# A change to a kernel

A Trainium2 kernel in raw Bass. Each change is traced through the code before it is run; then its result is given, and at the end why.

## The inputs

From the reference program:

~~~python
D_MODEL = 1024
BATCH = 1
SEQ = 256
DEPTH = 2
DEC_BATCH = 8
DEC_SEQ = 1
PAST_LEN = 2048
PAGE_SIZE = 128
LRU_WIDTH = D_MODEL
LRU_HEADS = 16
LRU_BLOCK = LRU_WIDTH // LRU_HEADS
CONV_A_WIDTH = 4
LRU_C = 8.0
SC_WIDTH = D_MODEL
CONV_B_WIDTH = 3
PLE_DIM = 256
D_FF = 3 * D_MODEL
N_EXPERTS = 8
TOP_K = 2
D_FF_EXPERT = 3 * D_MODEL // 2
N_DENSE = (DEPTH + 1) // 2
N_MOE = DEPTH // 2
EPS = 1e-6
IN_COLS = 2 * LRU_WIDTH + 3 * SC_WIDTH + 2 * D_MODEL
SPLIT_IDX = (LRU_WIDTH, 2 * LRU_WIDTH, 2 * LRU_WIDTH + SC_WIDTH,
             2 * LRU_WIDTH + 2 * SC_WIDTH, 2 * LRU_WIDTH + 3 * SC_WIDTH,
             2 * LRU_WIDTH + 3 * SC_WIDTH + D_MODEL)
kernel_name = "hawk_shortconv_parallel_hybrid_step"
~~~

The reference program's inputs, by name, type and shape:

~~~text
x_prompt: float32 [1, 256, 1024]
x_sample: float32 [8, 1, 1024]
state_lru_h: float32 [2, 8, 1024]
state_conv_a: float32 [2, 8, 3, 1024]
state_conv_b: float32 [2, 8, 2, 1024]
p_prompt: float32 [2, 1, 256, 256]
p_sample: float32 [2, 8, 1, 256]
norm_mix: float32 [2, 1024]
w_in: float32 [2, 1024, 7168]
conv_a_w: float32 [2, 4, 1024]
conv_a_b: float32 [2, 1024]
lru_wx: float32 [2, 16, 64, 64]
lru_bx: float32 [2, 1024]
lru_wa: float32 [2, 16, 64, 64]
lru_ba: float32 [2, 1024]
lru_lambda: float32 [2, 1024]
w_a_out: float32 [2, 1024, 1024]
conv_b_w: float32 [2, 3, 1024]
w_b_out: float32 [2, 1024, 1024]
w_o: float32 [2, 1024, 1024]
norm_ffn: float32 [2, 1024]
ffn_w_gu: float32 [1, 1024, 6144]
ffn_w_dn: float32 [1, 3072, 1024]
router: float32 [1, 1024, 8]
moe_w_gu: float32 [1, 8, 1024, 3072]
moe_w_dn: float32 [1, 8, 1536, 1024]
norm_ple: float32 [2, 1024]
w_ple_gate: float32 [2, 1024, 1024]
w_ple_proj: float32 [2, 256, 1024]
final_norm: float32 [1024]
~~~

## The kernel

This version passes the check below. Parts that the changes do not touch are left out, as marked.

~~~python
import math
from contextlib import ExitStack
import concourse.bass as bass
from concourse import mybir
F32 = mybir.dt.float32
F16 = mybir.dt.float16
ALU = mybir.AluOpType
ACT = mybir.ActivationFunctionType
AX = mybir.AxisListType
P = 128
SEQ, NSAMP, D, LAYERS = 256, 8, 1024, 2
T = SEQ + NSAMP
C = D // P
HEADS, HB = 16, 64
PLE, PC = 256, 2
FF, FE, NE = 3072, 1536, 8
EPS = 1e-6
WS, XS = 256.0, 16.0
UNSCALE = 1.0 / (WS * XS)
SLOTS = 4
# ... lines 21 to 27 stand in the diff
N_MIX = [0, MIX_U + (FFN_IT + 3) * SEC + SEC]
N_GU = N_MIX[0] + MIX_U
# ... lines 30 to 35 stand in the diff
A_EXT = 3 + T + 24
B_EXT = 2 + T + 16
def row_table():
    at, out = 0, {}
    for name, n in (("norm_mix", 2), ("conv_a_w", 8), ("conv_a_b", 2), ("lru_bx", 2), ("lru_ba", 2),
                    ("lru_lambda", 2), ("conv_b_w", 6), ("norm_ffn", 2), ("norm_ple", 2), ("final_norm", 1),
                    ("state_lru_h", 16), ("state_conv_a", 48), ("state_conv_b", 32)):
        out[name] = (at, n)
        at += n
# ... lines 45 to 51 stand in the diff
        def sb(name, shape, dt=F32):
            return ctx.enter_context(nc.sbuf_tensor(name, shape, dt))
        def sem(name):
            return ctx.enter_context(nc.semaphore(name))
        raw = sb("raw", [P, SLOTS, UNIT])
        wh = sb("wh", [P, SLOTS, UNIT], F16)
        wl = sb("wl", [P, SLOTS, UNIT], F16)
        h = sb("h", [P, C, T])
        xa = sb("xa", [P, C, A_EXT])
        ub = sb("ub", [P, C, B_EXT])
        ya = sb("ya", [P, C, T])
# ... lines 63 to 66 left out
        xn = sb("xn", [P, 2, C, T], F16)
        ga = sb("ga", [P, 2, C, T], F16)
        gb = sb("gb", [P, 2, C, T], F16)
# ... lines 70 to 72 left out
        ot = sb("ot", [P, 2, 2, T])
        var = sb("var", [P, T])
        std = sb("std", [P, T])
        rstd = sb("rstd", [P, T])
        rtmp = sb("rtmp", [P, T])
        ident = sb("ident", [P, P])
        ones = sb("ones", [P, P])
# ... lines 80 to 89 left out
        smq = sb("smq", [P, C, NSAMP])
        st = sb("st", [P, C, 30])
# ... lines 92 to 97 stand in the diff
        top = sb("top", [P, 3])
        den = sb("den", [P, 3])
        pr = sb("pr", [P, 3, NE])
# ... lines 101 to 105 left out
        hid = w1[:].rearrange("p a c t -> p (a c t)").bitcast(F16).rearrange("p (s c t) -> p s c t", s=2, c=24)
        w1_flat = w1[:].rearrange("p a c t -> p (a c t)")
        vrows = w1_flat[:, 0:D]
# ... lines 109 to 116 stand in the diff
        pair_u, pair_w = pair2[:, 0], pair2[:, 1]
        plew = side[:].rearrange("p a c n -> p (a c n)").rearrange("p (k n) -> p k n", k=PC)
        acc = ctx.enter_context(nc.psum_tensor("acc", [P, 4, 512], F32))
        aux = ctx.enter_context(nc.psum_tensor("aux", [P, 4, 512], F32))
        w_loaded = [sem(f"w_loaded{i}") for i in range(SLOTS)]
        hi_done, lo_done = sem("hi_done"), sem("lo_done")
        unit_mm = sem("unit_mm")
        evac_done = sem("evac_done")
        aux_full, aux_done = sem("aux_full"), sem("aux_done")
        ot_free, pair_free = sem("ot_free"), sem("pair_free")
        dv = sem("dv")
        vec_step, act_step = sem("vec_step"), sem("act_step")
        const_ready = sem("const_ready")
        small_loaded, x_loaded, p_loaded = sem("small_loaded"), sem("x_loaded"), sem("p_loaded")
        side_loaded = sem("side_loaded")
        sq_ready = sem("sq_ready")
        nf_ready, nh_ready, xn_ready = sem("nf_ready"), sem("nh_ready"), sem("xn_ready")
        ua_ready = sem("ua_ready")
# ... lines 135 to 144 stand in the diff
        AX_NORM, AX_GATES, AX_STATES, AX_PLE = [], [], [], []
        at = AX_P
        for l in range(LAYERS):
# ... lines 148 to 150 left out
            AX_NORM.append(AX_STATES[-1] + 1)
# ... lines 152 to 158 stand in the diff
        AX_NORM.append(at + 1)
# ... lines 160 to 162 left out
        def _(sp):
# ... lines 164 to 166 left out
            def load(n, src, slot, k, it=None, step=0):
                cols = src.shape[-1]
                if it is not None:
                    sp.wait_ge(hi_done, it * step + (n - LEAD))
                    sp.wait_ge(lo_done, it * step + (n - LEAD))
                elif n >= SLOTS:
                    sp.wait_ge(hi_done, n - LEAD)
                    sp.wait_ge(lo_done, n - LEAD)
                dst = raw[:, slot, 0:k * cols].rearrange("p (c m) -> p c m", c=k)
                sp.dma_start(dst, src).then_inc(w_loaded[slot], 16)
# ... lines 177 to 209 left out
            dn = a["moe_w_dn"][0].rearrange("e (c p) m -> p e c m", p=P)
            with sp.Fori(0, NE) as e:
                for u in range(MOE_GU):
                    col = (u % 2) * FE + (u // 2) * 256
# ... lines 214 to 221 stand in the diff
            sp.dma_start(o["y_prompt"][0, P:2 * P, :], yrows[:, 1, :]).then_inc(y_out, 16)
            sp.dma_start(o["y_sample"][:, 0, :], yrows[0:NSAMP, 2, :]).then_inc(y_out, 16)
            sp.wait_ge(y_out, 48)
        @block.gpsimd
        def _(pool):
            nc.gpsimd.memset(side[:], 0.0).then_inc(const_ready, 1)
            nc.gpsimd.memset(ident[:], 0.0).then_inc(const_ready, 1)
            nc.gpsimd.memset(ones[:], 1.0).then_inc(const_ready, 1)
            nc.gpsimd.memset(eps[:], EPS).then_inc(const_ready, 1)
            nc.gpsimd.memset(tiny[:], 1e-30).then_inc(const_ready, 1)
            nc.gpsimd.memset(xa[:, :, 0:3], 0.0).then_inc(const_ready, 1)
# ... lines 233 to 243 stand in the diff
                    for k in range(2):
                        at = k * HB
                        pool.dma_start(side[at:at + HB, g, :, at:at + HB], heads[k]).then_inc(side_loaded, 16)
# ... lines 247 to 250 left out
            for l in range(LAYERS):
# ... lines 252 to 254 left out
                for dst, r, n in ((o["conv_a_prompt"][l, 0], 0, 3), (o["conv_a_sample"][l, :, 2, :], 3, NSAMP),
                                  (o["conv_b_prompt"][l, 0], 11, 2), (o["conv_b_sample"][l, :, 1, :], 13, NSAMP),
                                  (o["lru_h_prompt"][l], 21, 1), (o["lru_h_sample"][l], 22, NSAMP)):
                    pool.dma_start(dst, rows[r:r + n, :]).then_inc(rows_out, 16)
# ... lines 259 to 266 stand in the diff
        def _(pe):
            ax = [0]
            def aux_bank():
                i = ax[0]
                ax[0] += 1
                if i >= 4:
                    pe.wait_ge(aux_done, i - 3)
                return aux[:, i % 4, :]
            def unit(n, slot, half, x, k_chunks, cols, x0=0, at=None, it=None, step=0):
                extra = 0 if it is None else it * step
                if it is not None:
                    pe.wait_ge(evac_done, extra + (n - 1))
                    pe.wait_ge(hi_done, extra + (n + 1))
# ... lines 280 to 286 stand in the diff
                tl = wl[:, slot, 0:k_chunks * cols].rearrange("p (c m) -> p c m", c=k_chunks)
                for m in range(cols // P):
                    bank = acc[:, 2 * half + m, 0:T]
# ... lines 290 to 306 left out
            def norm_stats():
                k = norms[0]
                norms[0] += 1
                bank = aux_bank()
                for c in range(C):
                    if c % 2 == 0:
# ... lines 313 to 319 stand in the diff
                for c in range(4):
                    last = nc.tensor.transpose(bank[:, c * P:c * P + N_ROWS], vrows[0:N_ROWS, (4 * g + c) * P:(4 * g + c + 1) * P],
                                               ident[0:N_ROWS, 0:N_ROWS])
                last.then_inc(aux_full, 1)
# ... lines 324 to 375 left out
            ple(0, N_PLE[0])
            mixer(1)
# ... lines 378 to 403 stand in the diff
            for t, (lo, n) in enumerate(((0, P), (P, P), (SEQ, NSAMP))):
                for g in range(2):
                    bank = aux_bank()
# ... lines 407 to 410 left out
        def _(act):
# ... lines 412 to 429 left out
            def aux_bank():
                i = ax[0]
                ax[0] += 1
                act.wait_ge(aux_full, i + 1)
                return aux[:, i % 4, :]
            def hi(n, size=UNIT, it=None, step=0, slot=None):
                s = n % SLOTS if slot is None else slot
                extra = 0 if it is None else it * step
                turn = 16 * (n // SLOTS + 1)
                act.wait_ge(w_loaded[s], turn if it is None else it * (16 * step // SLOTS) + turn)
                if n >= SLOTS:
                    act.wait_ge(unit_mm, (n - LEAD) if it is None else extra + (n - LEAD))
                nc.scalar.activation(wh[:, s, 0:size], raw[:, s, 0:size], ACT.Copy, scale=WS).then_inc(hi_done, 1)
            def psum_ready(n, it=None, step=0):
                act.wait_ge(unit_mm, n + 1 if it is None else it * step + (n + 1))
                return acc[:, 2 * (n % 2):2 * (n % 2) + 2, 0:T]
# ... lines 446 to 462 left out
            def evac(n, dst, func=ACT.Copy, scale=UNSCALE):
                nc.scalar.activation(dst, psum_ready(n), func, scale=scale).then_inc(evac_done, 1)
            def evac_ot(n):
                if ots[0] >= 2:
# ... lines 467 to 473 stand in the diff
                nc.scalar.activation(vec[:, 4 * g:4 * g + 4, 0:N_ROWS],
                                     aux_bank().rearrange("p (c r) -> p c r", c=4)[:, :, 0:N_ROWS],
                                     ACT.Copy).then_inc(aux_done, 1)
# ... lines 477 to 552 left out
            def gate_up(n, u, p, it, step, pairs):
                src = psum_ready(n, it, step)
                s = p % 2
                if u % 2 == 0:
                    act.wait_ge(pair_free, it * pairs + (prs[0] + p + 1))
                    nc.scalar.activation(pair_g[:, s], src, ACT.Copy, scale=UNSCALE)
                    nc.scalar.activation(pair_t[:, s], src, ACT.Tanh, scale=0.5 * UNSCALE).then_inc(evac_done, 1)
                else:
                    nc.scalar.activation(pair_u[:, s], src, ACT.Copy, scale=UNSCALE).then_inc(evac_done, 1)
# ... lines 562 to 573 left out
                    evac_ot(n)
            ple(0, N_PLE[0])
# ... lines 576 to 601 stand in the diff
                for g in range(2):
                    nc.scalar.activation(yrows[0:n, t, g * 512:(g + 1) * 512], aux_bank()[0:n, :],
                                         ACT.Copy).then_inc(aux_done, 1)
        @block.vector
        def _(vec_e):
# ... lines 607 to 610 left out
            def op(ins, s=dv, by=1):
                count[s] = count.get(s, 0) + by
                ins.then_inc(s, by)
                prev[0] = s
            def settle():
                s = prev[0]
                vec_e.wait_ge(s, count[s] if loop[0] is None else loop[0] * loop[1][s] + count[s])
            def lo(n, size=UNIT, it=None, step=0):
                s = n % SLOTS
                vec_e.wait_ge(hi_done, n + 1 if it is None else it * step + (n + 1))
# ... lines 621 to 627 stand in the diff
                vec_e.wait_ge(act_step, act_seen[0])
# ... lines 629 to 632 left out
            def square(i):
                op(V.tensor_tensor(sq[:, 2 * i:2 * i + 2, :], h[:, 2 * i:2 * i + 2, :], h[:, 2 * i:2 * i + 2, :],
                                   ALU.mult), sq_ready)
# ... lines 636 to 856 left out
            def ple(l, n):
                norm(v("norm_ple", l))
                vec_e.wait_ge(aux_done, AX_PLE[l])
                for u in range(SEC):
# ... lines 861 to 868 left out
                    op(V.scalar_tensor_tensor(out=h[:, s, :], in0=ya[:, s, :], scalar=0.5, in1=h[:, s, :],
# ... lines 870 to 889 stand in the diff
                    loop[:] = [it, rates]
                    body(it)
                loop[:] = [None, {}]
                for s, rate in rates.items():
                    assert count[s] - before.get(s, 0) == rate
                    count[s] += rate * (turns - 1)
# ... lines 896 to 905 left out
            for k in range(3):
                for u in range(SEC):
# ... lines 908 to 911 left out
                    if k == 2:
                        square(u)
# ... lines 914 to 919 stand in the diff
            op(V.tensor_tensor(pr[:], lg[:], top[:].unsqueeze(2).to_broadcast([P, 3, NE]), ALU.subtract), vec_step)
            for t in range(3):
# ... lines 922 to 928 left out
                op(V.tensor_tensor(cmp_a[:], cmp_a[:], cmp_b[:], ALU.add))
# ... lines 930 to 936 stand in the diff
            settle()
            op(V.tensor_reduce(den[:], pr[:], AX.X, ALU.add))
            settle()
            op(V.reciprocal(den[:], den[:]))
# ... lines 941 to 967 stand in the diff
        "w_in", "conv_a_w", "conv_a_b", "lru_wx", "lru_bx", "lru_wa", "lru_ba", "lru_lambda", "w_a_out", "conv_b_w",
        "w_b_out", "w_o", "norm_ffn", "ffn_w_gu", "ffn_w_dn", "router", "moe_w_gu", "moe_w_dn", "norm_ple",
# ... lines 970 to 989 left out
~~~

## The check

Each version is built for the chip and then run in the instruction-level simulator with its race detector on. The run must end, and the outputs must be finite and agree with the reference within bounds. A version can fail by a data race, a semaphore race, a deadlock, NaN or inf, wrong values, a read of memory that it has not written, or a refusal by the build. The simulator fills memory that was never written with NaN and refuses most reads of bytes that still belong to an earlier tile. The race detector takes semaphore waits and drains, with what follows from them, as order. Queue order serves between TensorE's matmuls and transposes, except in the row-tile case below; on another engine it does not order a compute instruction's write after an earlier compute instruction's read, whatever the distance. It also counts as data races, when nothing orders them, two engines on one PSUM bank and 32-partition quadrant, reads included; two matmuls from different row tiles of one tiling mode into one bank and quadrant; and two Pool instructions in which different Q7 cores both read or both write the same 16 partitions, the cores being counted from each operand's start partition. A wait on an engine's compute instruction covers its earlier compute instructions. Most reads of SBUF or PSUM bytes last written under another tensor's name are refused, padding included.

## Change 1, to the kernel above

~~~diff
--- before.py
+++ after.py
@@ -21,7 +21,12 @@
 UNIT = 2048
 LEAD = SLOTS - 1
 SEC = 4
-FFN_IT, MOE_GU, MOE_DN = FF // 512, 2 * FE // 256, D // P
+FFN_IT, MOE_GU, MOE_DN = FF // 512, 2 * FE // 256, 8
+EC = FE // P
+DN_K = EC // 4
+CAP = 96
+SPILLS = -(-T // CAP) - 1
+TOK = ((0, P), (P, P), (SEQ, NSAMP))
 MOE_U = MOE_GU + MOE_DN
 IN_SECTIONS = 7
 MIX_U = (IN_SECTIONS + 3) * SEC
@@ -30,6 +35,8 @@
 N_DN = N_GU + FFN_IT * SEC
 N_MOE = N_MIX[1] + MIX_U
 N_PLE = [N_DN + 3 * SEC, N_MOE + NE * MOE_U]
+MOE_EVAC = MOE_GU + 2
+UNCOUNTED = NE * (MOE_U - MOE_EVAC)
 N_END = N_PLE[1] + SEC
 IN_RUNS = [(1, 2, 1), (3, 1, 4), (4, 1, 3), (5, 2, 5)]
 GELU_C = math.sqrt(2.0 / math.pi)
@@ -45,7 +52,7 @@
     return out, at
 ROWS, N_ROWS = row_table()
 def moe_unit_size(u):
-    return UNIT if u % MOE_U < MOE_GU else 12 * P
+    return UNIT if u % MOE_U < MOE_GU else DN_K * 512
 def program(nc, a, o):
     ctx = ExitStack()
     with ctx:
@@ -92,6 +99,17 @@
         rows = sb("rows", [32, D])
         rt = sb("rt", [P, C, NE])
         lg = sb("lg", [P, 3, NE])
+        prs = sb("prs", [P, 3, NE + 1, 2], F16)
+        prs_e = sb("prs_e", [P, 3, 2], F16)
+        iota = sb("iota", [P, CAP])
+        slot_id = sb("slot_id", [P, 1])
+        pos = sb("pos", [P, 3, NE + 1])
+        over = sb("over", [NE, 1])
+        flag = sb("flag", [1, 1], mybir.dt.int32)
+        spare = sb("spare", [1, 1])
+        csr = sb("csr", [P, 2])
+        csl = sb("csl", [P, 1])
+        identh = sb("identh", [P, P], F16)
         cmp_a = sb("cmp_a", [P, NE, NE])
         cmp_b = sb("cmp_b", [P, NE, NE])
         rank = sb("rank", [P, 3, NE])
@@ -109,8 +127,23 @@
         xrows = w1_flat[:, D:D + 3 * D].rearrange("p (t n) -> p t n", t=3)
         prows = w1_flat[:, 4 * D:4 * D + 3 * LAYERS * PLE].rearrange("p (l t n) -> p l t n", l=LAYERS, t=3)
         yrows = w1_flat[:, 0:3 * D].rearrange("p (t n) -> p t n", t=3)
-        cx = w1_flat[:, 0:3 * NE * P].rearrange("p (t e n) -> p t e n", t=3, e=NE)
-        cb = ya
+        w1_half = w1_flat.bitcast(F16)
+        hid_e = w1_half[:, 0:2 * EC * CAP].rearrange("p (s c t) -> p s c t", s=2, c=EC)
+        at = 2 * EC * CAP
+        nt = w1_half[:, at:at + 6 * D].rearrange("p (s t n) -> p s t n", s=2, t=3)
+        at = (at + 6 * D) // 2
+        sel_f = w1_flat[:, at:at + T]
+        xg = ga[:].rearrange("p a c t -> p (a c t)")[:, 0:2 * C * CAP].rearrange("p (s c t) -> p s c t", s=2, c=C)
+        sel = ga[:].rearrange("p a c t -> p (a c t)")[:, 2 * C * CAP:2 * C * CAP + 3 * CAP].rearrange("p (t n) -> p t n", t=3)
+        ye = gb[:].rearrange("p a c t -> p (a c t)")[:, 0:2 * D].rearrange("p (s n) -> p s n", s=2)
+        sel_t = gb[:].rearrange("p a c t -> p (a c t)")[:, 2 * D:2 * D + T]
+        mask_t, cum = var[0:NE, :], rtmp[0:NE, :]
+        pb = ya
+        ow = xa[:].rearrange("p c t -> p (c t)")[:, 0:UNIT]
+        ub_flat = ub[:].rearrange("p c t -> p (c t)")
+        xg_f = ub_flat[:, 0:C * CAP].rearrange("p (c t) -> p c t", c=C)
+        hid_f = ub_flat[:, C * CAP:(C + EC) * CAP].rearrange("p (c t) -> p c t", c=EC)
+        y_f = ub_flat[:, (C + EC) * CAP:(C + EC) * CAP + P]
         pair = sa[:].rearrange("p (k s c) t -> p k s c t", k=2, s=2)
         pair_g, pair_t = pair[:, 0], pair[:, 1]
         pair2 = sg[:].rearrange("p (k s c) t -> p k s c t", k=2, s=2)
@@ -135,10 +168,20 @@
         ga_ready, gb_ready, xm_ready = sem("ga_ready"), sem("gb_ready"), sem("xm_ready")
         st_ready, rows_out = sem("st_ready"), sem("rows_out")
         hid_ready = sem("hid_ready")
-        cx_ready = sem("cx_ready")
+        mask_ready, pos_ready = sem("mask_ready"), sem("pos_ready")
+        sel_ready, selt_ready = sem("sel_ready"), sem("selt_ready")
+        gat_full, gat_done = sem("gat_full"), sem("gat_done")
+        sc_full, sc_done = sem("sc_full"), sem("sc_done")
+        csl_ready = sem("csl_ready")
+        ys_ready = sem("ys_ready")
+        sp_sel, sp_gat, sp_x, sp_csl = sem("sp_sel"), sem("sp_gat"), sem("sp_x"), sem("sp_csl")
+        sp_w, sp_used = sem("sp_w"), sem("sp_used")
+        sp_mm, sp_gu, sp_hid = sem("sp_mm"), sem("sp_gu"), sem("sp_hid")
+        sp_ye, sp_sc, sp_h, sp_pass = sem("sp_ye"), sem("sp_sc"), sem("sp_h"), sem("sp_pass")
         y_out, old_out = sem("y_out"), sem("old_out")
         def v(name, layer=0, k=0):
             return ROWS[name][0] + layer + k
+        N_CONST = 14 + NE
         AX_VEC = 2
         AX_H = AX_VEC + C
         AX_P = AX_H + LAYERS * PC
@@ -152,7 +195,10 @@
             at = AX_NORM[-1]
             if l == 1:
                 AX_LOGITS = at + 1
-                AX_CB = at = AX_LOGITS + NE
+                AX_NT = AX_LOGITS + 6
+                AX_MASK = AX_NT + 1
+                AX_POS = AX_MASK + 1
+                AX_PB = at = AX_POS + NE
             AX_NORM.append(at + 1)
             AX_PLE.append(AX_NORM[-1] + C)
             at = AX_PLE[-1]
@@ -214,8 +260,9 @@
                     load(n0 + u, gu[:, bass.ds(e, 1), :, col:col + 256].rearrange("p e c m -> p (e c) m"),
                          u % SLOTS, C, e, MOE_U)
                 for u in range(MOE_DN):
-                    load(n0 + MOE_GU + u, dn[:, bass.ds(e, 1), :, u * P:(u + 1) * P].rearrange("p e c m -> p (e c) m"),
-                         u % SLOTS, FE // P, e, MOE_U)
+                    half, k = u // 4, u % 4 * DN_K
+                    src = dn[:, bass.ds(e, 1), k:k + DN_K, half * 512:(half + 1) * 512]
+                    load(n0 + MOE_GU + u, src.rearrange("p e c m -> p (e c) m"), u % SLOTS, DN_K, e, MOE_U)
             matrix(a["w_ple_gate"][1], N_PLE[1])
             sp.wait_ge(aux_done, AX_OUT + 6)
             sp.dma_start(o["y_prompt"][0, 0:P, :], yrows[:, 0, :]).then_inc(y_out, 16)
@@ -233,11 +280,19 @@
             nc.gpsimd.memset(ub[:, :, 0:2], 0.0).then_inc(const_ready, 1)
             nc.gpsimd.memset(tri[:], 0.0).then_inc(const_ready, 1)
             nc.gpsimd.memset(lg[:], 0.0).then_inc(const_ready, 1)
-            pool.wait_ge(const_ready, 9)
+            nc.gpsimd.memset(pos[:], -1.0).then_inc(const_ready, 1)
+            nc.gpsimd.memset(prs[:], 0.0).then_inc(const_ready, 1)
+            nc.gpsimd.iota(iota[:], pattern=[[1, CAP]], base=0, channel_multiplier=0,
+                           allow_small_or_imprecise_dtypes=True).then_inc(const_ready, 1)
+            nc.gpsimd.iota(slot_id[:], pattern=[[0, 1]], base=0, channel_multiplier=1,
+                           allow_small_or_imprecise_dtypes=True).then_inc(const_ready, 1)
+            pool.wait_ge(const_ready, 13)
             nc.gpsimd.affine_select(out=ident[:], in_=ident[:], compare_op=ALU.not_equal, fill=1.0, base=0,
                                     pattern=[[-1, P]], channel_multiplier=1).then_inc(const_ready, 1)
             for e in range(1, NE):
                 nc.gpsimd.memset(tri[:, e, 0:e], 1.0).then_inc(const_ready, 1)
+            pool.wait_ge(const_ready, 14)
+            nc.gpsimd.tensor_copy(identh[:], ident[:]).then_inc(const_ready, 1)
             def side_gates(l):
                 for g, w in enumerate((a["lru_wx"], a["lru_wa"])):
                     heads = w[l].rearrange("(c two) i j -> two i c j", two=2)
@@ -259,8 +314,31 @@
                 if l + 1 < LAYERS:
                     pool.wait_ge(aux_full, AX_PLE[l])
                     nc.gpsimd.memset(side[:], 0.0).then_inc(const_ready, 1)
-                    pool.wait_ge(const_ready, 18)
+                    pool.wait_ge(const_ready, N_CONST + 1)
                     side_gates(l + 1)
+            pool.wait_ge(aux_done, AX_POS)
+            spilled = pool.value_load(flag[0:1, 0:1], min_val=0, max_val=1)
+            gu = a["moe_w_gu"][0].rearrange("e (c p) (g j m) -> p e g j c m", p=P, g=2, j=EC)
+            dn = a["moe_w_dn"][0].rearrange("e (c p) (j m) -> p e j c m", p=P, j=C)
+            with pool.If(spilled > 0):
+                with pool.Fori(0, SPILLS) as p:
+                    with pool.Fori(0, NE) as e:
+                        with pool.Fori(0, EC) as j:
+                            pool.wait_ge(sp_used, (p * NE + e) * (EC + C) + (j + 1))
+                            for g in range(2):
+                                src = gu[:, bass.ds(e, 1), g, bass.ds(j, 1), :, :]
+                                pool.dma_start(ow[:, g * 1024:(g + 1) * 1024].rearrange("p (c m) -> p c m", c=C),
+                                               src.rearrange("p e j c m -> p (e j c) m")).then_inc(sp_w, 16)
+                        with pool.Fori(0, C) as j:
+                            pool.wait_ge(sp_used, (p * NE + e) * (EC + C) + (j + (EC + 1)))
+                            src = dn[:, bass.ds(e, 1), bass.ds(j, 1), :, :]
+                            for g in range(2):
+                                c = EC // 2
+                                pool.dma_start(ow[:, g * c * P:(g + 1) * c * P].rearrange("p (c m) -> p c m", c=c),
+                                               src[:, :, :, g * c:(g + 1) * c].rearrange("p e j c m -> p (e j c) m")
+                                               ).then_inc(sp_w, 16)
+            with pool.Else():
+                pool.nop()
             pool.wait_ge(rows_out, 16 * 6 * LAYERS)
             pool.wait_ge(old_out, 32 * LAYERS)
         @block.tensor
@@ -280,7 +358,7 @@
                     pe.wait_ge(lo_done, extra + (n + 1))
                 else:
                     if n >= 2:
-                        pe.wait_ge(evac_done, n - 1)
+                        pe.wait_ge(evac_done, n - 1 - (UNCOUNTED if n >= N_PLE[1] else 0))
                     pe.wait_ge(hi_done, n + 1)
                     pe.wait_ge(lo_done, n + 1)
                 th = wh[:, slot, 0:k_chunks * cols].rearrange("p (c m) -> p c m", c=k_chunks)
@@ -313,7 +391,7 @@
                         pe.wait_ge(sq_ready, 4 * k + c // 2 + 1)
                     last = nc.tensor.matmul(bank[:, 0:T], ones[:], sq[:, c, :], start=(c == 0), stop=(c == C - 1))
                 last.then_inc(aux_full, 1)
-            pe.wait_ge(const_ready, 17)
+            pe.wait_ge(const_ready, N_CONST)
             pe.wait_ge(small_loaded, 16 * (len(ROWS) + 1))
             for g in range(2):
                 bank = aux_bank()
@@ -378,26 +456,145 @@
             norm_stats()
             pe.wait_ge(xn_ready, 4 * 5)
             bank = aux_bank()
-            for t, (lo, n) in enumerate(((0, P), (P, P), (SEQ, NSAMP))):
+            for t, (lo, n) in enumerate(TOK):
                 for c in range(C):
                     last = nc.tensor.matmul(bank[0:n, t * NE:(t + 1) * NE], nf[:, c, lo:lo + n], rt[:, c, :],
                                             start=(c == 0), stop=(c == C - 1))
             last.then_inc(aux_full, 1)
-            pe.wait_ge(cx_ready, 1)
+            for s in range(2):
+                for t, (lo, n) in enumerate(TOK):
+                    bank = aux_bank().bitcast(F16)
+                    for c in range(C):
+                        last = nc.tensor.transpose(bank[0:n, c * P:(c + 1) * P], xn[:, s, c, lo:lo + n], identh[:])
+                    last.then_inc(aux_full, 1)
+            pe.wait_ge(mask_ready, 1)
+            bank = aux_bank()
+            for t, (lo, n) in enumerate(TOK):
+                last = nc.tensor.transpose(bank[0:NE, lo:lo + n], rank[0:n, t, :], ident[0:n, 0:n])
+            last.then_inc(aux_full, 1)
+            pe.wait_ge(pos_ready, 1)
+            bank = aux_bank()
+            for t, (lo, n) in enumerate(TOK):
+                nc.tensor.transpose(bank[0:n, t * NE:(t + 1) * NE], cum[:, lo:lo + n], ident[0:NE, 0:NE])
+            nc.tensor.matmul(bank[0:1, 3 * NE:3 * NE + 1], over[:], ones[0:NE, 0:1], start=True,
+                             stop=True).then_inc(aux_full, 1)
             for e in range(NE):
                 bank = aux_bank()
-                for t, (lo, n) in enumerate(((0, P), (P, P), (SEQ, NSAMP))):
-                    last = nc.tensor.matmul(bank[:, lo:lo + n], cx[0:n, t, e, :], ident[0:n, 0:n], start=True, stop=True)
-                last.then_inc(aux_full, 1)
-            n0 = N_MOE
+                nc.tensor.matmul(bank[0:CAP, 0:T], ident[0:NE, e:e + 1].to_broadcast([NE, CAP]), cum, start=True,
+                                 stop=True).then_inc(aux_full, 1)
+            pe.wait_ge(aux_done, AX_PB)
+            spilled = pe.value_load(flag[0:1, 0:1], min_val=0, max_val=1)
+            with pe.If(spilled > 0):
+                with pe.Fori(0, SPILLS) as p:
+                    with pe.Fori(0, NE) as e:
+                        q = p * NE + e
+                        pe.wait_ge(sp_sel, q + 1)
+                        pe.wait_ge(sp_h, q * C + 1)
+                        for c in range(C):
+                            bank = aux[:, c // 4, (c % 4) * CAP:(c % 4 + 1) * CAP]
+                            for i in range(6):
+                                t, n = i // 2, TOK[i // 2][1]
+                                nc.tensor.matmul(bank, nt[0:n, i % 2, t, c * P:(c + 1) * P], sel[0:n, t, :],
+                                                 start=(i == 0), stop=(i == 5))
+                        for t, (_, n) in enumerate(TOK):
+                            last = nc.tensor.matmul(aux[0:CAP, 2, 0:2], sel[0:n, t, :], prs_e[0:n, t, :],
+                                                    start=(t == 0), stop=(t == 2))
+                        last.then_inc(sp_gat, 1)
+                        pe.wait_ge(sp_x, q + 1)
+                        with pe.Fori(0, EC) as j:
+                            pe.wait_ge(sp_w, (q * (EC + C) + j) * 32 + 32)
+                            pe.wait_ge(sp_gu, q * EC + (j + 1))
+                            for g in range(2):
+                                for k in range(C):
+                                    w = ow[:, g * 1024 + k * P:g * 1024 + (k + 1) * P]
+                                    last = nc.tensor.matmul(acc[:, g, 0:CAP], w, xg_f[:, k, :], start=(k == 0),
+                                                            stop=(k == C - 1))
+                            last.then_inc(sp_used, 1)
+                        pe.wait_ge(sp_hid, (q + 1) * EC + 1)
+                        with pe.Fori(0, C) as j:
+                            pe.wait_ge(sp_w, (q * (EC + C) + j) * 32 + (EC + 1) * 32)
+                            for k in range(EC):
+                                last = nc.tensor.matmul(acc[0:CAP, 2, 0:P], hid_f[:, k, :], ow[:, k * P:(k + 1) * P],
+                                                        start=(k == 0), stop=(k == EC - 1))
+                            last.then_inc(sp_used, 1)
+                            pe.wait_ge(sp_ye, q * C + (j + 1))
+                            pe.wait_ge(sp_h, q * C + (j + 1))
+                            nc.tensor.matmul(acc[:, 3, 0:T], y_f[0:CAP, :], sel_f[0:CAP, :], start=True,
+                                             stop=True).then_inc(sp_sc, 1)
+                        pe.wait_ge(sp_h, (q + 1) * C + 1)
+            with pe.Else():
+                pe.nop()
+            def gather(adds):
+                for g in range(4):
+                    pe.wait_ge(sc_done, adds(g + 5))
+                    for c in (2 * g, 2 * g + 1):
+                        for s in range(2):
+                            at = (c % 2 * 2 + s) * CAP
+                            for t, (_, n) in enumerate(TOK):
+                                last = nc.tensor.matmul(aux[:, g, at:at + CAP], nt[0:n, s, t, c * P:(c + 1) * P],
+                                                        sel[0:n, t, :], start=(t == 0), stop=(t == 2))
+                    if g == 3:
+                        for t, (_, n) in enumerate(TOK):
+                            last = nc.tensor.matmul(aux[0:CAP, g, 4 * CAP:4 * CAP + 2], sel[0:n, t, :], prs_e[0:n, t, :],
+                                                    start=(t == 0), stop=(t == 2))
+                    last.then_inc(gat_full, 1)
+            def scatter(chunks, free):
+                for c in chunks:
+                    free(c)
+                    nc.tensor.matmul(aux[:, c % 4, 0:T], ye[0:CAP, 0, c * P:(c + 1) * P], sel_t[0:CAP, :],
+                                     start=True, stop=False)
+                    nc.tensor.matmul(aux[:, c % 4, 0:T], ye[0:CAP, 1, c * P:(c + 1) * P], sel_t[0:CAP, :],
+                                     start=False, stop=True).then_inc(sc_full, 1)
+            pe.wait_ge(sel_ready, 1)
+            gather(lambda i: i)
             with pe.Fori(0, NE) as e:
+                pe.wait_ge(gat_done, e * 4 + 4)
                 for u in range(MOE_GU):
-                    unit(n0 + u, u % SLOTS, u % 2, xn, C, 256, it=e, step=MOE_U)
+                    n = N_MOE + u
+                    pe.wait_ge(evac_done, e * MOE_EVAC + (n - 1))
+                    pe.wait_ge(hi_done, e * MOE_U + (n + 1))
+                    pe.wait_ge(lo_done, e * MOE_U + (n + 1))
+                    th = wh[:, u % SLOTS, :].rearrange("p (c m) -> p c m", c=C)
+                    tl = wl[:, u % SLOTS, :].rearrange("p (c m) -> p c m", c=C)
+                    for m in range(2):
+                        bank = acc[:, u % 2, m * CAP:(m + 1) * CAP]
+                        for k in range(C):
+                            hi, lo = th[:, k, m * P:(m + 1) * P], tl[:, k, m * P:(m + 1) * P]
+                            nc.tensor.matmul(bank, hi, xg[:, 0, k, :], start=(k == 0), stop=False)
+                            nc.tensor.matmul(bank, hi, xg[:, 1, k, :], start=False, stop=False)
+                            last = nc.tensor.matmul(bank, lo, xg[:, 0, k, :], start=False, stop=(k == C - 1))
+                    last.then_inc(unit_mm, 1)
+                    if u == 1:
+                        pe.wait_ge(ys_ready, e * 2 + 2)
+                        pe.wait_ge(selt_ready, e + 1)
+                        scatter(range(4), lambda i: None)
+                    if u == 3:
+                        scatter(range(4, 8), lambda i: pe.wait_ge(sc_done, e * 8 + (8 + i - 3)))
+                pe.wait_ge(sel_ready, e + 2)
+                gather(lambda i: e * 8 + (i + 8))
                 for u in range(MOE_DN):
-                    at = None
-                    if u == 0:
-                        at = {2 * i: (hid_ready, e * 6 + (12 + i + 1)) for i in range(6)}
-                    unit(n0 + MOE_GU + u, u % SLOTS, u % 2, hid, FE // P, P, at=at, it=e, step=MOE_U)
+                    n = N_MOE + MOE_GU + u
+                    half, k0 = u // 4, u % 4 * DN_K
+                    pe.wait_ge(hi_done, e * MOE_U + (n + 1))
+                    pe.wait_ge(lo_done, e * MOE_U + (n + 1))
+                    if k0 == 0:
+                        pe.wait_ge(ys_ready, e * 2 + (half + 1))
+                    th = wh[:, u % SLOTS, 0:DN_K * 512].rearrange("p (c m) -> p c m", c=DN_K)
+                    tl = wl[:, u % SLOTS, 0:DN_K * 512].rearrange("p (c m) -> p c m", c=DN_K)
+                    for k in range(DN_K):
+                        if half == 0 and (k0 + k) % 2 == 0:
+                            pe.wait_ge(hid_ready, e * 6 + (FFN_IT * 2 + (k0 + k) // 2 + 1))
+                        bank = acc[0:CAP, 2 + half, :]
+                        first, end = k0 + k == 0, k0 + k == EC - 1
+                        nc.tensor.matmul(bank, hid_e[:, 0, k0 + k, :], th[:, k, :], start=first, stop=False)
+                        nc.tensor.matmul(bank, hid_e[:, 0, k0 + k, :], tl[:, k, :], start=False, stop=False)
+                        last = nc.tensor.matmul(bank, hid_e[:, 1, k0 + k, :], th[:, k, :], start=False, stop=end)
+                    last.then_inc(unit_mm, 1)
+            pe.wait_ge(ys_ready, 2 * NE + 2)
+            pe.wait_ge(selt_ready, NE + 1)
+            pe.wait_ge(gat_done, 4 * NE + 4)
+            scatter(range(8), lambda i: pe.wait_ge(sc_done, 8 + 8 * NE + i - 3) if i >= 4 else None)
+            pe.wait_ge(sc_done, 8 * NE + 16)
             ple(1, N_PLE[1])
             norm_stats()
             pe.wait_ge(nf_ready, 4 * 7)
@@ -467,7 +664,7 @@
                     act.wait_ge(ot_free, ots[0] - 1)
                 evac(n, ot[:, ots[0] % 2])
                 ots[0] += 1
-            act.wait_ge(const_ready, 17)
+            act.wait_ge(const_ready, N_CONST)
             for n in range(LEAD):
                 hi(n)
             for g in range(2):
@@ -576,26 +773,88 @@
             mixer(1)
             stats()
             norm_hi()
-            nc.scalar.activation(lg[:, 0:2, :], aux_bank()[:, 0:2 * NE].rearrange("p (t e) -> p t e", e=NE), ACT.Copy)
-            nc.scalar.activation(lg[0:NSAMP, 2, :], aux[0:NSAMP, (ax[0] - 1) % 4, 2 * NE:3 * NE],
-                                 ACT.Copy).then_inc(aux_done, 1)
+            bank = aux_bank()
+            nc.scalar.activation(lg[:, 0:2, :], bank[:, 0:2 * NE].rearrange("p (t e) -> p t e", e=NE), ACT.Copy)
+            nc.scalar.activation(lg[0:NSAMP, 2, :], bank[0:NSAMP, 2 * NE:3 * NE], ACT.Copy).then_inc(aux_done, 1)
+            def rows_of_tokens(fills):
+                for i in fills:
+                    n = TOK[i % 3][1]
+                    nc.scalar.activation(nt[0:n, i // 3, i % 3, :], aux_bank().bitcast(F16)[0:n, :],
+                                         ACT.Copy).then_inc(aux_done, 1)
+            rows_of_tokens(range(4))
             from_vector()
             nc.scalar.activation(pr[:], pr[:], ACT.Exp).then_inc(*tell())
+            rows_of_tokens(range(4, 6))
+            nc.scalar.activation(mask_t, aux_bank()[0:NE, 0:T], ACT.Copy).then_inc(aux_done, 1)
+            bank = aux_bank()
+            for t, (_, n) in enumerate(TOK):
+                nc.scalar.activation(pos[0:n, t, 0:NE], bank[0:n, t * NE:(t + 1) * NE], ACT.Copy)
+            nc.scalar.activation(flag[:], bank[0:1, 3 * NE:3 * NE + 1], ACT.Sign).then_inc(aux_done, 1)
             for e in range(NE):
-                nc.scalar.activation(cb[:, e, :], aux_bank()[:, 0:T], ACT.Copy).then_inc(aux_done, 1)
-            n0 = N_MOE
-            ot0 = ots[0]
+                nc.scalar.activation(pb[0:CAP, e, :], aux_bank()[0:CAP, 0:T], ACT.Copy).then_inc(aux_done, 1)
+            act.wait_ge(aux_done, AX_POS)
+            spilled = act.value_load(flag[0:1, 0:1], min_val=0, max_val=1)
+            with act.If(spilled > 0):
+                with act.Fori(0, SPILLS) as p:
+                    with act.Fori(0, NE) as e:
+                        q = p * NE + e
+                        act.wait_ge(sp_gat, q + 1)
+                        for g in range(2):
+                            nc.scalar.activation(xg_f[:, 4 * g:4 * g + 4, :],
+                                                 aux[:, g, 0:4 * CAP].rearrange("p (c t) -> p c t", c=4),
+                                                 ACT.Copy, scale=1.0 / XS)
+                        nc.scalar.activation(csr[0:CAP, :], aux[0:CAP, 2, 0:2], ACT.Copy).then_inc(sp_x, 1)
+                        with act.Fori(0, EC) as j:
+                            act.wait_ge(sp_used, q * (EC + C) + (j + 2))
+                            act.wait_ge(sp_hid, q * EC + (j + 1))
+                            nc.scalar.activation(pair_g[:, 0, 0, 0:CAP], acc[:, 0, 0:CAP], ACT.Copy)
+                            nc.scalar.activation(pair_t[:, 0, 0, 0:CAP], acc[:, 0, 0:CAP], ACT.Tanh, scale=0.5)
+                            nc.scalar.activation(pair_u[:, 0, 0, 0:CAP], acc[:, 1, 0:CAP],
+                                                 ACT.Copy).then_inc(sp_gu, 1)
+                        act.wait_ge(sp_csl, q + 1)
+                        with act.Fori(0, C) as j:
+                            act.wait_ge(sp_used, q * (EC + C) + (j + (EC + 2)))
+                            nc.scalar.activation(y_f[0:CAP, :], acc[0:CAP, 2, 0:P], ACT.Identity,
+                                                 scale=csl[0:CAP, :]).then_inc(sp_ye, 1)
+                            act.wait_ge(sp_sc, q * C + (j + 1))
+            with act.Else():
+                act.nop()
+            def gathered(fills, seen):
+                for g in fills:
+                    act.wait_ge(gat_full, seen(g + 1))
+                    last = nc.scalar.activation(xg[:, :, 2 * g:2 * g + 2, :].rearrange("p s c t -> p c s t"),
+                                                aux[:, g, 0:4 * CAP].rearrange("p (c s t) -> p c s t", c=2, s=2),
+                                                ACT.Copy)
+                    if g == 3:
+                        last = nc.scalar.activation(csr[0:CAP, :], aux[0:CAP, g, 4 * CAP:4 * CAP + 2], ACT.Copy)
+                    last.then_inc(gat_done, 1)
+            gathered(range(4), lambda i: i)
             with act.Fori(0, NE) as e:
                 for u in range(MOE_GU):
-                    hi(n0 + u + LEAD, moe_unit_size(u + LEAD), e, MOE_U)
-                    gate_up(n0 + u, u, u // 2, e, MOE_U, 6)
+                    n = N_MOE + u
+                    hi(n + LEAD, moe_unit_size(u + LEAD), e, MOE_U)
+                    act.wait_ge(unit_mm, e * MOE_U + (n + 1))
+                    src = acc[:, u % 2, 0:2 * CAP].rearrange("p (c t) -> p c t", c=2)
+                    k = u // 2 % 2
+                    if u % 2 == 0:
+                        act.wait_ge(pair_free, e * 6 + (2 * FFN_IT + u // 2 + 1))
+                        nc.scalar.activation(pair_g[:, k, :, 0:CAP], src, ACT.Copy, scale=UNSCALE)
+                        nc.scalar.activation(pair_t[:, k, :, 0:CAP], src, ACT.Tanh,
+                                             scale=0.5 * UNSCALE).then_inc(evac_done, 1)
+                    else:
+                        nc.scalar.activation(pair_u[:, k, :, 0:CAP], src, ACT.Copy, scale=UNSCALE).then_inc(evac_done, 1)
                 for u in range(MOE_DN):
-                    hi(n0 + MOE_GU + u + LEAD, moe_unit_size(MOE_GU + u + LEAD), e, MOE_U)
-                    src = psum_ready(n0 + MOE_GU + u, e, MOE_U)
-                    act.wait_ge(ot_free, e * MOE_DN + (ot0 + u - 1))
-                    nc.scalar.activation(ot[:, (ot0 + u) % 2, 0, :], src[:, 0, :], ACT.Copy,
-                                         scale=UNSCALE).then_inc(evac_done, 1)
-            ots[0] += NE * MOE_DN
+                    n = N_MOE + MOE_GU + u
+                    hi(n + LEAD, moe_unit_size(MOE_GU + u + LEAD), e, MOE_U)
+                    if u < 2:
+                        gathered((2 * u, 2 * u + 1), lambda i: e * 4 + (i + 4))
+                    if u in (4, 7):
+                        half = u // 5
+                        act.wait_ge(unit_mm, e * MOE_U + (N_MOE + MOE_GU + 4 * half + 4))
+                        act.wait_ge(csl_ready, e + 1)
+                        act.wait_ge(sc_full, e * 8 + 8)
+                        nc.scalar.activation(ye[0:CAP, 0, half * 512:(half + 1) * 512], acc[0:CAP, 2 + half, :],
+                                             ACT.Identity, scale=csl[0:CAP, :]).then_inc(evac_done, 1)
             ple(1, N_PLE[1])
             stats()
             for t, n in enumerate((P, P, NSAMP)):
@@ -621,7 +880,8 @@
                 op(V.scalar_tensor_tensor(out=wl[:, s, 0:size], in0=raw[:, s, 0:size], scalar=WS,
                                           in1=wh[:, s, 0:size], op0=ALU.mult, op1=ALU.subtract), lo_done)
             def evacuated(n, it=None, step=0):
-                vec_e.wait_ge(evac_done, n + 1 if it is None else it * step + (n + 1))
+                n += 1 - (UNCOUNTED if n >= N_PLE[1] else 0)
+                vec_e.wait_ge(evac_done, n if it is None else it * step + n)
             act_seen = [0]
             def from_scalar():
                 act_seen[0] += 1
@@ -870,20 +1130,15 @@
                                               op0=ALU.mult, op1=ALU.add))
                     settle()
                     square(u)
-            def hidden(p, dst_hi, dst_lo, weight=None):
-                k = p % 2
-                op(V.scalar_tensor_tensor(out=pair_w[:, k], in0=pair_t[:, k], scalar=1.0, in1=pair_g[:, k],
-                                          op0=ALU.add, op1=ALU.mult))
-                settle()
-                if weight is not None:
-                    op(V.tensor_tensor(pair_w[:, k], pair_w[:, k], weight, ALU.mult))
-                    settle()
-                op(V.scalar_tensor_tensor(out=pair_w[:, k], in0=pair_w[:, k], scalar=0.5 * XS, in1=pair_u[:, k],
-                                          op0=ALU.mult, op1=ALU.mult), pair_free)
-                settle()
-                op(V.tensor_copy(dst_hi, pair_w[:, k]))
-                settle()
-                op(V.tensor_tensor(dst_lo, pair_w[:, k], dst_hi, ALU.subtract), hid_ready)
+            def hidden(p, dst_hi, dst_lo, n=T):
+                w, t, g, u = (x[:, p % 2, :, 0:n] for x in (pair_w, pair_t, pair_g, pair_u))
+                op(V.scalar_tensor_tensor(out=w, in0=t, scalar=1.0, in1=g, op0=ALU.add, op1=ALU.mult))
+                settle()
+                op(V.scalar_tensor_tensor(out=w, in0=w, scalar=0.5 * XS, in1=u, op0=ALU.mult, op1=ALU.mult), pair_free)
+                settle()
+                op(V.tensor_copy(dst_hi, w))
+                settle()
+                op(V.tensor_tensor(dst_lo, w, dst_hi, ALU.subtract), hid_ready)
             def run_loop(turns, rates, body):
                 before = dict(count)
                 with vec_e.Fori(0, turns) as it:
@@ -914,6 +1169,8 @@
             ple(0, N_PLE[0])
             mixer(1)
             norm(v("norm_ffn", 1))
+            op(V.memset(ye[0:CAP], 0.0), ys_ready, 2)
+            op(V.memset(sel_t[0:CAP, :], 0.0), selt_ready)
             vec_e.wait_ge(aux_done, AX_LOGITS)
             op(V.tensor_reduce(top[:], lg[:], AX.X, ALU.max))
             settle()
@@ -930,7 +1187,7 @@
                 settle()
                 op(V.tensor_reduce(rank[:, t, :], cmp_a[:], AX.X, ALU.add))
                 settle()
-            op(V.tensor_scalar(rank[:], rank[:], 1.5, None, ALU.is_lt))
+            op(V.tensor_scalar(rank[:], rank[:], 1.5, None, ALU.is_lt), mask_ready)
             settle()
             from_scalar()
             op(V.tensor_tensor(pr[:], pr[:], rank[:], ALU.mult))
@@ -941,27 +1198,105 @@
             settle()
             op(V.tensor_tensor(pr[:], pr[:], den[:].unsqueeze(2).to_broadcast([P, 3, NE]), ALU.mult))
             settle()
-            op(V.tensor_copy(cx.rearrange("p t e n -> p (t e) n"),
-                             pr[:].rearrange("p t e -> p (t e)").unsqueeze(2).to_broadcast([P, 3 * NE, P])), cx_ready)
-            vec_e.wait_ge(aux_done, AX_CB)
+            op(V.tensor_scalar(prs[:, :, 0:NE, 0], pr[:], XS, None, ALU.mult))
+            settle()
+            op(V.scalar_tensor_tensor(out=prs[:, :, 0:NE, 1], in0=pr[:], scalar=XS, in1=prs[:, :, 0:NE, 0],
+                                      op0=ALU.mult, op1=ALU.subtract))
+            vec_e.wait_ge(aux_done, AX_MASK)
+            op(V.tensor_tensor_scan(out=cum, data0=mask_t, data1=mask_t, initial=0.0, op0=ALU.add, op1=ALU.max))
+            settle()
+            op(V.tensor_scalar(over[:], cum[:, T - 1:T], float(CAP), None, ALU.is_gt))
+            op(V.tensor_tensor(cum, cum, mask_t, ALU.mult))
+            settle()
+            op(V.tensor_scalar(cum, cum, -1.0, None, ALU.add), pos_ready)
+            def one_hot(e, sig):
+                for t in range(3):
+                    op(V.tensor_scalar(sel[:, t, :], iota[:], pos[:, t, bass.ds(e, 1)], None, ALU.is_equal))
+                op(V.tensor_copy(prs_e[:], prs[:, :, bass.ds(e, 1), :].rearrange("p t e s -> p t (e s)")), sig)
+            vec_e.wait_ge(aux_done, AX_POS)
+            vec_e.wait_ge(aux_done, AX_PB)
+            spilled = vec_e.value_load(flag[0:1, 0:1], min_val=0, max_val=1)
+            with vec_e.If(spilled > 0):
+                for s in (sp_gu, sp_hid, sp_h, sp_used):
+                    V.memset(spare[:], 0.0).then_inc(s, 1)
+                with vec_e.Fori(0, SPILLS) as p:
+                    V.tensor_scalar(pos[:], pos[:], -float(CAP), None, ALU.add)
+                    V.tensor_scalar(pb[0:CAP], pb[0:CAP], -float(CAP), None, ALU.add).then_inc(sp_pass, 1)
+                    vec_e.wait_ge(sp_pass, p + 1)
+                    with vec_e.Fori(0, NE) as e:
+                        q = p * NE + e
+                        for t in range(3):
+                            V.tensor_scalar(sel[:, t, :], iota[:], pos[:, t, bass.ds(e, 1)], None, ALU.is_equal)
+                        V.tensor_copy(prs_e[:], prs[:, :, bass.ds(e, 1), :].rearrange("p t e s -> p t (e s)"))
+                        V.tensor_scalar(sel_f[0:CAP, :], pb[0:CAP, bass.ds(e, 1), :].rearrange("p e t -> p (e t)"),
+                                        slot_id[0:CAP, :], None, ALU.is_equal).then_inc(sp_sel, 1)
+                        vec_e.wait_ge(sp_x, q + 1)
+                        V.scalar_tensor_tensor(out=csl[0:CAP, :], in0=csr[0:CAP, 0:1], scalar=1.0, in1=csr[0:CAP, 1:2],
+                                               op0=ALU.mult, op1=ALU.add).then_inc(sp_csl, 1)
+                        with vec_e.Fori(0, EC) as j:
+                            vec_e.wait_ge(sp_gu, q * EC + (j + 2))
+                            V.scalar_tensor_tensor(out=pair_w[:, 0, 0, 0:CAP], in0=pair_t[:, 0, 0, 0:CAP], scalar=1.0,
+                                                   in1=pair_g[:, 0, 0, 0:CAP], op0=ALU.add,
+                                                   op1=ALU.mult).then_inc(sp_mm, 1)
+                            vec_e.wait_ge(sp_mm, q * EC + (j + 1))
+                            dst = hid_f[:, bass.ds(j, 1), :].rearrange("p c t -> p (c t)")
+                            V.scalar_tensor_tensor(out=dst, in0=pair_w[:, 0, 0, 0:CAP], scalar=0.5,
+                                                   in1=pair_u[:, 0, 0, 0:CAP], op0=ALU.mult,
+                                                   op1=ALU.mult).then_inc(sp_hid, 1)
+                        with vec_e.Fori(0, C) as j:
+                            vec_e.wait_ge(sp_sc, q * C + (j + 1))
+                            hc = h[:, bass.ds(j, 1), :].rearrange("p c t -> p (c t)")
+                            V.scalar_tensor_tensor(out=hc, in0=acc[:, 3, 0:T], scalar=1.0 / XS, in1=hc,
+                                                   op0=ALU.mult, op1=ALU.add).then_inc(sp_h, 1)
+                V.tensor_scalar(pos[:], pos[:], float(CAP * SPILLS), None, ALU.add)
+                V.tensor_scalar(pb[0:CAP], pb[0:CAP], float(CAP * SPILLS), None, ALU.add).then_inc(sp_pass, 1)
+                vec_e.wait_ge(sp_pass, SPILLS + 1)
+            with vec_e.Else():
+                vec_e.nop()
+            def slot_weights():
+                op(V.tensor_tensor(csl[0:CAP, :], csr[0:CAP, 0:1], csr[0:CAP, 1:2], ALU.add))
+                settle()
+                op(V.tensor_scalar(csl[0:CAP, :], csl[0:CAP, :], UNSCALE, None, ALU.mult), csl_ready)
+            def add_scattered(c, seen):
+                vec_e.wait_ge(sc_full, seen(c + 1))
+                op(V.scalar_tensor_tensor(out=h[:, c, :], in0=aux[:, c % 4, 0:T], scalar=1.0 / XS, in1=h[:, c, :],
+                                          op0=ALU.mult, op1=ALU.add), sc_done)
+            op(V.memset(spare[:], 0.0), sc_done, 8)
+            one_hot(0, sel_ready)
+            vec_e.wait_ge(gat_done, 4)
+            slot_weights()
             def expert(e):
                 for u in range(MOE_U):
                     n = N_MOE + u
                     lo(n + LEAD, moe_unit_size(u + LEAD), e, MOE_U)
                     if u < MOE_GU and u % 2:
-                        evacuated(n, e, MOE_U)
                         p = u // 2
-                        hidden(p, hid[:, 0, 2 * p:2 * p + 2, :], hid[:, 1, 2 * p:2 * p + 2, :],
-                               cb[:, bass.ds(e, 1), :].to_broadcast([P, 2, T]))
-                    if u >= MOE_GU:
-                        evacuated(n, e, MOE_U)
-                        c = u - MOE_GU
-                        op(V.tensor_tensor(h[:, c, :], h[:, c, :], ot[:, (ots[0] + c) % 2, 0, :], ALU.add), ot_free)
-            run_loop(NE, {lo_done: MOE_U, dv: 3 * 6, pair_free: 6, hid_ready: 6, ot_free: MOE_DN}, expert)
-            ots[0] += NE * MOE_DN
-            settle()
-            for i in range(C // 2):
-                square(i)
+                        vec_e.wait_ge(evac_done, e * MOE_EVAC + (n + 1))
+                        hidden(p, hid_e[:, 0, 2 * p:2 * p + 2, :], hid_e[:, 1, 2 * p:2 * p + 2, :], CAP)
+                    if 2 <= u < 6:
+                        for c in (2 * u - 4, 2 * u - 3):
+                            add_scattered(c, lambda i: e * 8 + i)
+                    if u == 6:
+                        op(V.tensor_scalar(sel_t[0:CAP, :], pb[0:CAP, bass.ds(e, 1), :].rearrange("p e t -> p (e t)"),
+                                           slot_id[0:CAP, :], None, ALU.is_equal), selt_ready)
+                    if u == 7:
+                        one_hot(e + 1, sel_ready)
+                    if u in (MOE_GU + 5, MOE_U - 1):
+                        half = (u - MOE_GU) // 6
+                        vec_e.wait_ge(evac_done, e * MOE_EVAC + (N_MOE + MOE_GU + half + 1))
+                        s = slice(half * 512, (half + 1) * 512)
+                        op(V.scalar_tensor_tensor(out=ye[0:CAP, 1, s], in0=acc[0:CAP, 2 + half, :],
+                                                  scalar=csl[0:CAP, :], in1=ye[0:CAP, 0, s],
+                                                  op0=ALU.mult, op1=ALU.subtract), ys_ready)
+                vec_e.wait_ge(gat_done, e * 4 + 8)
+                slot_weights()
+            run_loop(NE, {lo_done: MOE_U, dv: 2 * 6 + 3 + 1, pair_free: 6, hid_ready: 6, ys_ready: 2, sc_done: 8,
+                          selt_ready: 1, sel_ready: 1, csl_ready: 1}, expert)
+            for c in range(C):
+                add_scattered(c, lambda i: NE * 8 + i)
+                if c % 2:
+                    settle()
+                    square(c // 2)
             ple(1, N_PLE[1])
             norm(v("final_norm"), split=False)
 _INS = ["x_prompt", "x_sample", "state_lru_h", "state_conv_a", "state_conv_b", "p_prompt", "p_sample", "norm_mix",
~~~

### Trace

1. The hunks, in order.
 - Constants: `DN_K` = 3, `CAP` = 96, `SPILLS` = ceil(264/96)-1 = 2, `MOE_EVAC` = 14, `UNCOUNTED` = 8*(20-14) = 48.
 - `moe_unit_size` uses 3*512.
 - New tensors: `prs`, `prs_e`, `iota`, `slot_id`, `pos`, `over`, `flag`, `spare`, `csr`, `csl`, `identh`.
 - New views over `w1`, `ga`, `gb`, `var`, `rtmp`, `ya`, `xa`, `ub`.
 - New semaphores, `N_CONST` and AX numbers.
 - SP loads down weights in thirds of K by 512-column halves.
 - Pool: four more constants, `identh`, a spill branch.
 - PE: token transposes, mask, positions, `pb` broadcasts, spill branch, gather/scatter loop.
 - ACT: the matching evacuations and spill branch.
 - DVE: mask scan, one-hots, spill branch, scatter adds, slot weights, loop rates.

2. Constants on Pool. The first memsets give 9, then `pos`, `prs` and two iotas give 13, which `pool.wait_ge(const_ready, 13)` waits for. `affine_select` is 14, seven `tri` memsets reach 21, `identh` is 22 = 14+8 = `N_CONST`. The wait for 14 ahead of `identh` could be doubted, since `tri` increments follow; they sit later on the same queue, and a completed one covers the earlier `affine_select`. The re-zeroing of `side` waits for 23, which is its own increment. The counts agree.

3. The aux fills. PE order after the logits is 6 token transposes, mask, positions, 8 broadcasts. That matches `AX_NT = AX_LOGITS + 6`, `AX_MASK`, `AX_POS`, `AX_PB = AX_POS + NE`. ACT increments `aux_done` 6, 1, 1 and 8 times. ACT stops at `from_vector()` after four fills; DVE reaches the `pr` subtract on `AX_LOGITS` alone, so there is no circular wait. An fp16 transpose output of 8*128 halfwords is 2 KiB, exactly one bank, in input dtype.

4. DVE, mask to positions. After `vec_e.wait_ge(aux_done, AX_MASK)` the scan writes `cum`, then `settle()`. Next come
 `op(V.tensor_scalar(over[:], cum[:, T - 1:T], float(CAP), None, ALU.is_gt))`
 `op(V.tensor_tensor(cum, cum, mask_t, ALU.mult))`
 The first reads column 263 of `rtmp[0:8]`. The second writes columns 0..263 of the same partitions. Is there a wait between them? `op` only counts, calls `then_inc` and sets `prev[0]`; it waits for nothing. The next `settle()` stands after the second op. So a VectorE write follows a VectorE read of the same 32 bytes with queue order alone. The check says that queue order on an engine other than TensorE does not order a compute instruction's write after an earlier compute instruction's read, whatever the distance. No semaphore wait or drain falls between, and nothing makes the pair conditional. This is a data race on every schedule.

5. Could the values still be right there? The Trainium skill, on VectorE, describes a drain after each op as a start-to-start gap, not a visibility fence. Numbers may well come out right, but the detector judges order, so step 4 is not undone.

6. The same pattern at the end of `expert`. At u = 19 (`MOE_U - 1`) the op for `ye[0:CAP, 1, s]` reads `scalar=csl[0:CAP, :]`. Then `vec_e.wait_ge(gat_done, e * 4 + 8)`, then `slot_weights()` writes `csl[0:CAP, :]`. Does the `gat_done` wait imply that the `ye` op finished? For e = 0 it needs 8 increments, the last made by ACT at down unit 1 out of a PE gather that depends on `sel_ready` and `sc_done`, both signalled by earlier DVE ops. None depends on the last `ys_ready`. So `csl` is a second write after read without order, met in the first trip.

7. PSUM in the loop. Gate units use acc banks 0 and 1, down halves banks 2 and 3. For e = 0, u = 0, PE waits `evac_done` N_MOE-1, and bank 0 last belonged to an even unit, evacuated by then. For e = 1 the value is N_MOE+13, past the gate evacuations. The down half 0 of e = 1 waits `ys_ready` 3: the 2 preset plus expert 0's first half. DVE reads bank 2 after `evac_done`, hence after ACT. These banks are kept apart.

8. Scatter and gather. `sc_done` starts at 8 by `op(V.memset(spare[:], 0.0), sc_done, 8)`, after `AX_PB`. The first gather waits 5..8. In trip e the scatter of chunks 0-3 follows `gat_done` e*4+4; chunk 4 waits e*8+9, the add of chunk 0; chunk 7 waits e*8+12. The gather inside the trip waits e*8+13..16. The last trip ends with e = 7 needing 72 adds, and the tail needs 80 = 8*8+16. `sel_ready` e+2 comes from DVE u = 7, after its adds at u = 2..5. No deadlock shows.

9. Loop rates: `dv` is 6*2 from `hidden`, 3 from `one_hot`, 1 from `slot_weights`: 16, as `2 * 6 + 3 + 1`. `evac_done` per trip is 12+2 = 14. After the loop units are offset by 48, which matches `n - 1 - (UNCOUNTED ...)`.

10. Unwritten bytes. `one_hot(e + 1)` at e = 7 reads `pos[:, t, 8]` and `prs[..., 8, :]`, set by Pool's memsets to -1 and 0. `ye` and `sel_t` are zeroed for the first scatter, and `ys_ready` 2 and `selt_ready` 1 cover that. `csr` is written with g = 3 before `gat_done` 4. Nothing unwritten is read there.

11. Spill branch, briefly. `flag` is written with the `AX_POS` increment and every engine that loads it waits for `AX_POS`. Presets of 1 on `sp_gu`, `sp_hid`, `sp_h` and `sp_used` account for the `+ 1` terms. Whether it runs depends on the routing. It lies after step 4 in any case.

12. Weighing. Step 4 is unconditional and is met before the expert loop; step 6 is the same kind, later. No build refusal or deadlock was found in the printed lines; some `norm` and `mixer` lines are left out. The forecast is that the race detector reports VectorE's write of `cum` against its preceding read for `over`.

Verdict before the run: it fails with a data race (chance of passing: 10 in 100).

### Result

The version failed with a data race.

~~~text
RaceCondition: Single-core race (core 0)
WRITE(rtmp) without proper synchronization with prior op READ(rtmp) which is DVE instruction #652, but this WRITE is only synchronized with DVE instructions through #651.
Prior Instruction I-8601 : DVE TensorScalarPtr wait:S[dv]>=354 out=[dt.float32@over_set:[[1, 8], [1, 1]]] in=[dt.float32@rtmp_set+263:[[264, 8], [1, 1]], 96] op0=AluOpType.is_gt reverse0=False op1=AluOpType.bypass reverse1=False apply_transpose=False is_tensor_scalar_addr=False is_scalar_tensor_tensor=False is_tensor_tensor_scan=False negate_second_output=False  update:S[dv]++1
Current Instruction I-8602 : DVE TensorTensor out=[dt.float32@rtmp_set:[[264, 8], [1, 264]]] in=[dt.float32@rtmp_set:[[264, 8], [1, 264]], dt.float32@var_set:[[264, 8], [1, 264]]] op=AluOpType.mult  update:S[dv]++1
~~~

## Trying a fix

Step 4 of the trace already found this: the prior I-8601 is the `over` read at `rtmp_set+263`, and I-8602 is the `cum` multiply, synchronized only through #651 when #652 is needed. A repair supplies a completion wait between them. Step 6's `csl` pair is the same slip and needs one too.

~~~diff
--- before.py
+++ after.py
@@ -1207,4 +1207,5 @@
             settle()
             op(V.tensor_scalar(over[:], cum[:, T - 1:T], float(CAP), None, ALU.is_gt))
+            settle()
             op(V.tensor_tensor(cum, cum, mask_t, ALU.mult))
             settle()
@@ -1289,4 +1290,5 @@
                                                   scalar=csl[0:CAP, :], in1=ye[0:CAP, 0, s],
                                                   op0=ALU.mult, op1=ALU.subtract), ys_ready)
+                settle()
                 vec_e.wait_ge(gat_done, e * 4 + 8)
                 slot_weights()
~~~

The first `settle()` waits for the `dv` increment of the `over` read before `cum` is rewritten. The second waits for `ys_ready` from the last `ye` op, with its loop rate of 2, before `slot_weights()` rewrites `csl`. Neither adds an increment, so the rates hold, and both wait only on VectorE's own finished work, so no cycle arises. The main risk is a second fault in the expert loop, the spill branch or left-out lines that this early stop hid. Chance of passing: 77 in 100.

The patched version passed the check.

The pass confirms that a completion wait behind the `over` read cures the reported race; the patched version was not run on a chip. The added order is what each pair lacked, and the change is kept whole. The `settle()` before `slot_weights()` follows the same rule, but no run tested it alone, so its need rests on step 6's reading.

## Why change 1 failed

The deciding rule is the check's: queue order on an engine other than TensorE does not order a compute instruction's write after an earlier compute instruction's read. The old code had no such pair here, because `over` and `cum` came with the change; `op` only counts and increments, and it takes a wait such as `settle()`, or a drain, to order the two.

On a chip (not run), harm is unlikely. The Trainium skill's TensorE page calls the VectorE queue strict FIFO, and its VectorE page gives `tensor_tensor` no two-port mode, so column 263 is written last of 264, after a one-element read. The VectorE page's stale-read measurement concerns a read after a write.

The trace in hindsight. Step 4 decided it, and its 32 bytes (8 partitions of 4 bytes) hold. Step 8 has one false phrase, "needing 72 adds": the value 72 on `sc_done` is the preset 8 plus 64 adds. Step 1 is wrong that SP loads the down weights in thirds of K: `DN_K` is 3 of the 12 chunks of `EC`, so each load takes a quarter. Step 11 is loose in one point: PE waits for the later `AX_PB` and not for `AX_POS`, which that wait covers.

Step 6's second fault was never reported by a run: the first stop comes earlier, and the patched version mends both at once. Step 4 leaned on no left-out line; step 7's account of what the banks held before the loop rests partly on left-out lines.

To carry over. When an instruction on an engine other than TensorE reads bytes that a later instruction of the same engine writes, look for a semaphore wait or a drain that puts the write after the finished read. In a kernel whose helper only counts and increments, such a read and write by two compute instructions, with no such order between them, are likely a race for this check.
